# A change to a kernel

A Trainium2 kernel in raw Bass. Each change is traced through the code before it is run; then its result is given, and at the end why.

## The inputs

From the reference program:

~~~python
D_MODEL = 2048
BATCH = 1
SEQ = 512
DEPTH = 2
DEC_BATCH = 8
DEC_SEQ = 1
PAST_LEN = 2048
PAGE_SIZE = 128
GROUP_W = D_MODEL // 4
MIX_W = 4 * GROUP_W
A_HEADS = 4
A_HD = GROUP_W // A_HEADS
IDX_HEADS = 8
IDX_DIM = 64
TOPK_MAX = 256
Q_BLOCK = 128
R_HEADS = 4
R_DV = GROUP_W // R_HEADS
R_DK = R_DV // 2
R_QK = R_HEADS * R_DK
ROPE_BASE = 10000.0
M_HEADS = 4
M_DV = GROUP_W // M_HEADS
M_DK = M_DV // 2
M_QK = M_HEADS * M_DK
CONV_W = 4
G_HEADS = 4
G_DV = GROUP_W // G_HEADS
G_DK = G_DV // 2
G_QK = G_HEADS * G_DK
G_LOWRANK = 16
G_TAU = 16.0
CHUNK = 128
PLE_DIM = 256
EPS = 1e-6
N_IN = sum(w for _, w in IN_SPLITS)
kernel_name = 'hybrid_dsa_retention_mlstm_gla_step'
take_rows = jax.vmap(lambda a, i: a[i])
~~~

The reference program's inputs, by name, type and shape:

~~~text
x_prompt: float32 [1, 512, 2048]
x_sample: float32 [8, 1, 2048]
cache_k: float32 [2, 160, 128, 4, 128]
cache_v: float32 [2, 160, 128, 4, 128]
cache_kidx: float32 [2, 160, 128, 64]
page_table: int32 [8, 16]
state_ret: float32 [2, 8, 4, 64, 128]
state_mlstm_c: float32 [2, 8, 4, 128, 64]
state_mlstm_n: float32 [2, 8, 4, 64]
state_mlstm_m: float32 [2, 8, 4]
state_mlstm_conv: float32 [2, 8, 3, 512]
state_gla: float32 [2, 8, 4, 64, 128]
p_prompt: float32 [2, 1, 512, 256]
p_sample: float32 [2, 8, 1, 256]
norm_g: float32 [2, 2048]
w_in: float32 [2, 2048, 7776]
conv_w: float32 [2, 4, 512]
conv_b: float32 [2, 512]
m_igate_b: float32 [2, 4]
m_fgate_b: float32 [2, 4]
gla_wg2: float32 [2, 16, 256]
gla_bg2: float32 [2, 256]
ret_norm_g: float32 [2, 512]
mlstm_norm_g: float32 [2, 512]
gla_norm_g: float32 [2, 512]
w_out: float32 [2, 2048, 2048]
ple_w: float32 [2, 256, 2048]
ple_gate_w: float32 [2, 2048, 2048]
final_g: float32 [2048]
~~~

## The kernel

This version passes the check below. Parts that the changes do not touch are left out, as marked.

~~~python
import math
from contextlib import ExitStack
import concourse.bass as bass
import numpy as np
from concourse import mybir
from concourse.alu_op_type import AluOpType as ALU
F32 = mybir.dt.float32
F32R = mybir.dt.float32r
I32 = mybir.dt.int32
U32 = mybir.dt.uint32
ACT = mybir.ActivationFunctionType
AX = mybir.AxisListType
P = 128
D = 2048
KB = D // P
T = 512
B = 8
N = T + B
HALF = N // 2
TH, BH = T // 2, B // 2
DEPTH = 2
H = 4
GW = 512
DK, DV = 64, 128
C = 128
NCH = T // C
PLE = 256
PAGES, PAGE = 16, 128
PAST = PAGES * PAGE
POOL = 160
TOPK_P = 128
TOPK_S = 256
IH, ID = 8, 64
EPS = 1e-6
NEG = -1e30
# ... lines 36 to 40 left out
ROWS, _r = {}, 0
for _n in ("a_iq", "a_ik", "gates", "a_q", "a_k", "a_v", "a_z", "r_q", "r_k", "r_v", "r_z",
           "m_q", "m_k", "m_v", "m_z", "m_o", "g_q", "g_k", "g_v", "g_z"):
    ROWS[_n] = _r
    _r += {"a_ik": P, "gates": P}.get(_n, dict(SPLITS).get(_n, 0))
NU = _r
TI = NU // P
TO = D // P
GATE_ROW = {"g_lr": 0, "m_i": 32, "m_f": 64, "a_iw": 96}
assert TI % 2 == 0 and TO % 2 == 0
TILES = TI + 2 * TO + 2
KH = KB // 2
IN_ITEMS = 2 * TI
# ... lines 54 to 64 stand in the diff
for _c in range(T // C):
    PLAN += [(f"M{_c}.in", 1), (f"M{_c}.more", 0), (f"M{_c}.out", 1)]
PLAN += [("Ms.num", 2), ("Ms.normed", 0), ("in end", IN_ITEMS), ("G.logit", 2)]
for _c in range(T // C):
    PLAN += [(f"G{_c}.ready", 1), (f"G{_c}.in", 1), (f"G{_c}.out", 1)]
PLAN += [("Gs.state", 1), ("Gs.normed", 0), ("out end", TO)]
# ... lines 71 to 80 stand in the diff
        US[_n] = _r
        _w = 1 if _n in ("a_ik", "gates") else 4
# ... lines 83 to 107 left out
def tables():
    f = np.float32
    def table(where, width, **parts):
# ... lines 111 to 121 left out
    con = table(CON, NCON, ident=np.eye(P), ones=np.ones((P, P)), tri=q >= s, pen=np.where(q <= s, 0, NEG),
                gam=np.exp(g), expand=np.repeat(np.eye(B), H, 1), starts=np.tile(np.arange(PAGES) * PAGE, (P, 1)),
                delta=np.tile((np.arange(P)[:, None] // PAGES == np.arange(B)), (1, IH)) * (IH ** -0.5 * ID ** -0.5))
# ... lines 125 to 134 left out
    def step(self, name):
        if self.known:
            assert self.order[self.n % len(self.order)] == name, (name, self.order[self.n % len(self.order)])
        elif name not in self.order:
            self.order.append(name)
        self.n += 1
        return 1
    def at(self, layer, name):
        return layer * len(self.order) + (self.order.index(name) + 1 if self.known else 1)
def trunk(nc, ins, outs, order):
    known = bool(order)
    with ExitStack() as ctx:
        def sb(name, shape, dt=F32):
            return ctx.enter_context(nc.sbuf_tensor(name, shape, dt))
        def sem(name):
            return ctx.enter_context(nc.semaphore(name))
# ... lines 151 to 161 left out
        gat = sb("gat", [P, 2, HALF])
        ut = sb("ut", [P, TI, 2, BH])
        vn, att, on, tA, tB = (sb(x, [P, 512]) for x in ("vn", "att", "on", "tA", "tB"))
        kn, qi = sb("kn", [P, 256]), sb("qi", [P, 256])
        st = [sb(f"st{x}", [P, 4 * DV]) for x in "rmg"]
        nst = sb("nst", [P, H])
        gr = sb("gr", [P, 2, 2, HALF])
        ik = gr[:, 0]
        gcs = sb("gcs", [P, 24])
# ... lines 171 to 176 left out
        pg = sb("pg", [P, 8], I32)
        sm = sb("sm", [P, 48])
        eps = sb("eps", [P, 1])
        gp = [ctx.enter_context(nc.psum_tensor(f"gp{s}", [P, 2, 512], F32)) for s in range(2)]
        pA, pB, pC, pD = (ctx.enter_context(nc.psum_tensor(x, [P, 512], F32)) for x in ("pA", "pB", "pC", "pD"))
        def cn(name, rows=P):
            lo, hi = CON[name]
            return con[0:rows, lo:hi]
# ... lines 185 to 187 left out
        def flat(i, width=2048, rows=P):
            return slot[i][0:rows].rearrange("p a j t -> p (a j t)")[:, 0:width]
        ident = cn("ident")
        wide = lambda i: slot[i].rearrange("p a j t -> p a (j t)")
# ... lines 192 to 199 left out
        o32 = att[0:H * B, 3 * DK:3 * DK + DV]
# ... lines 201 to 212 stand in the diff
        q4, k4, v4 = (st[0][0:H * B, P * i:P * i + P] for i in range(3))
        logits = st[1][0:H * B, 0:TOPK_S + 1]
# ... lines 215 to 222 left out
        def bcast(ap, axis, shape):
            return ap.unsqueeze(axis).to_broadcast(shape)
# ... lines 225 to 228 left out
        emptied = [sem(f"tile_emptied{q}") for q in range(2)]
        stored = [sem(f"u_stored{s}") for s in range(2)]
        sig_done = [sem(f"gate_sigmoid{s}") for s in range(2)]
        s_in, s_par, s_y = sem("inputs_landed"), sem("params_landed"), sem("y_stored")
        s_ple = sem("ple_landed")
        eps_set, zeroed = sem("eps_set"), sem("zeroed")
        pe_done, act_done, dve_done = sem("pe_steps_done"), sem("act_steps_done"), sem("dve_steps_done")
        pe_at, act_at, dve_at = (Steps(order.setdefault(x, []), known) for x in ("pe", "act", "dve"))
        pe_done_last, act_done_last, dve_done_last = sem("pe_last_steps"), sem("act_last_steps"), sem("dve_last_steps")
        pe_last, act_last, dve_last = (Steps(order.setdefault(x, []), known) for x in ("pe_last", "act_last", "dve_last"))
# ... lines 239 to 246 stand in the diff
        ret_stored, ret_sample_stored, mix_stored = sem("ret_stored"), sem("ret_sample_stored"), sem("mix_stored")
        mlstm_conv_stored, mlstm_stored, mlstm_sample_stored = (sem(x) for x in (
            "mlstm_conv_stored", "mlstm_stored", "mlstm_sample_stored"))
        mlstm_kq_stored, mlstm_gates_stored = sem("mlstm_kq_stored"), sem("mlstm_gates_stored")
        gla_stored, gla_sample_stored, scores_stored = sem("gla_stored"), sem("gla_sample_stored"), sem("scores_stored")
        rows_stored = [sem(f"rows{i}_stored") for i in range(2)]
        NROWS = [(len(US_GROUPS) + 1) // 2, len(US_GROUPS) // 2]
# ... lines 254 to 269 left out
            def upto(self, point):
                end = min(PLAN_END[point] + self.shift, self.limit)
                if end > self.pos:
                    run(self.eng, self.pos, end, self.serve(self.L))
                    self.pos = end
# ... lines 275 to 279 left out
        u, usr, mix = outs["u"], ins["usr"], ins["mix"]
        u_tiles = lambda L, name, n: u[L * TI + ROWS[name] // P:L * TI + ROWS[name] // P + n].rearrange("a p n -> p a n")
        def u_stored(eng, L, tiles=TI):
            for q in range(2):
                eng.wait_ge(stored[q], 16 * (L * (TI // 2) + (tiles + 1 - q) // 2) + 16)
        @block.sync
# ... lines 286 to 291 stand in the diff
                if multiplied:
# ... lines 293 to 307 left out
            ahead = Window(sp, serve, 4, 2 * FREE_TILES + 4, IN_ITEMS + TO + 2)
# ... lines 309 to 319 left out
                sp.dma_start(slot[0][:].rearrange("p a j t -> p a (j t)"), u_tiles(L, "r_q", 4)).then_inc(ret_landed, 16)
# ... lines 321 to 324 left out
                sp.dma_start(slot[2][:].rearrange("p a j t -> p a (j t)"), u_tiles(L, "r_v", 4)).then_inc(ret_landed, 16)
# ... lines 326 to 344 left out
                    sp.dma_start(wide(0)[:, :, 3 + TH * half:3 + TH * half + TH], u_tiles(L, "m_q", 4)[:, :, HALF * half:HALF * half + TH]).then_inc(mlstm_landed, 16)
# ... lines 346 to 386 left out
            def gla(L):
                u_stored(sp, L)
                sp.wait_ge(dve_done, dve_at.at(L, "Ms.gated"))
                for i, name in ((0, "g_q"), (1, "g_v"), (2, "g_z")):
                    sp.dma_start(wide(i), u_tiles(L, name, 4)).then_inc(gla_landed, 16)
                ahead.upto("G3.out")
                sp.wait_ge(dve_done, dve_at.at(L, "G3.gated"))
                sp.dma_start(flat(4), ins["s_gla"][L]).then_inc(gla_state_landed, 16)
                rows_of_v(L, gla_state_landed, "g_v", 5)
                store_state(L, gla_stored, "gla_p", st[2])
                ahead.upto("Gs.state")
# ... lines 398 to 437 stand in the diff
                sp.wait_ge(mix_stored, 16 * (MIXES * L + 1))
# ... lines 439 to 441 left out
            def rows(L, *groups):
                for g in groups:
                    sp.wait_ge(act_done, act_at.at(L, f"rows{g}"))
                    lo, n = US_START[g], len(US_GROUPS[g]) * P
                    sp.dma_start(usr[L, :, lo:lo + n], (tA, tB)[g % 2][0:B, 0:n]).then_inc(rows_stored[g % 2], 16)
            for t in range(2):
                w_in_tile(0, t)
            for L in range(DEPTH):
                if L:
                    sp.wait_ge(dve_done, dve_at.at(L - 1, "h_gated"))
                sp.dma_start(par[:, :], ins["par"][L]).then_inc(s_par, 16)
                with sp.Fori(2, FREE_TILES + 2) as t:
# ... lines 454 to 463 stand in the diff
                gla(L)
                sp.wait_ge(dve_done, dve_at.at(L, "Gs.gated"))
                sp.wait_ge(gla_sample_stored, 16 * (L + 1))
                sp.dma_start(slot[5][:, 0:2], ins["p"][L]).then_inc(s_ple, 16)
# ... lines 468 to 489 left out
        def _(pool):
# ... lines 491 to 500 left out
                return lambda p, o, within_in: cut_low(o % 2, p * 2 + (L * TILES + o // 2))
# ... lines 502 to 516 stand in the diff
                for n in range(16):
                    if n % 4 == 0:
                        pool.wait_ge(dve_done, dve_at.at(L, f"As.k{n // 4}"))
                    gather(values_gathered[n // 4], L, gathered(n), ins["cache_v"], rowi[:, n % 2 * B + n // 2:n % 2 * B + n // 2 + 1])
# ... lines 521 to 526 stand in the diff
                cuts.begin(L)
                dsa(L)
# ... lines 529 to 536 left out
        def _(act):
# ... lines 538 to 560 left out
            cuts = Window(act, serve, 2, 2 * FREE_TILES + 2, IN_ITEMS + TO + 2)
# ... lines 562 to 566 left out
            def rows(L, *groups):
                for g in groups:
                    n = len(US_GROUPS[g]) * P
                    act.wait_ge(pe_done, pe_at.at(L, f"rows{g}"))
                    if L or g >= 2:
                        act.wait_ge(rows_stored[g % 2], 16 * (L * NROWS[g % 2] + g // 2))
                    act.activation((tA, tB)[g % 2][0:B, 0:n], (pA, pB)[g % 2][0:B, 0:n], ACT.Copy).then_inc(act_done, act_at.step(f"rows{g}"))
# ... lines 574 to 621 left out
            def gla(L):
# ... lines 623 to 629 left out
                for c in range(NCH):
# ... lines 631 to 646 left out
                    act.activation(vn[:, :], pA[:, :], ACT.Copy).then_inc(act_done, act_at.step(f"G{c}.kv"))
# ... lines 648 to 650 left out
                for k in range(2):
                    last = act.activation(kn[:, B * k:B * k + B].rearrange("p (j b) -> p j b", j=2), slot[3][:, k, :, TH:HALF], ACT.Exp)
                last.then_inc(act_done, act_at.step("Gs.ea"))
# ... lines 654 to 659 stand in the diff
                for c in range(NCH):
                    act.wait_ge(pe_done, pe_at.at(L, f"A.v{c}"))
                    act.activation(vT(c), (pA, pB)[c % 2][:, :], ACT.Copy).then_inc(act_done, act_at.step(f"A.v{c}"))
                act.activation(slot[3], slot[3], ACT.Silu)
                act.wait_ge(rows_stored[0], 16 * (NROWS[0] * L + 3))
                act.wait_ge(rows_stored[1], 16 * (NROWS[1] * L + 2))
                for c in range(NCH):
# ... lines 667 to 688 left out
                    exp(3)
# ... lines 690 to 707 stand in the diff
            for L in range(DEPTH):
# ... lines 709 to 719 left out
                with act.Fori(0, FREE_TILES // 2) as p:
                    for q in range(2):
                        for s in range(2):
# ... lines 723 to 729 stand in the diff
                rows(L, 6)
# ... lines 731 to 734 left out
                for s in range(2):
                    act.wait_ge(consumed[s], L * TILES + TI + 1)
# ... lines 737 to 762 left out
                def gates(p, cuts=2):
# ... lines 764 to 783 left out
        @block.tensor
# ... lines 785 to 791 stand in the diff
                for k in range(KH):
# ... lines 793 to 813 left out
            tiles = Window(pe, serve, 0, 2 * FREE_TILES)
# ... lines 815 to 820 left out
            def turn_heads(L, tag, n=H, rows=P):
                pe.wait_ge(dve_done, dve_at.at(L, tag + ".normed"))
                for a in range(n):
                    last = pe.transpose(pC[:, a * P:a * P + rows], on[0:rows, a * DV:a * DV + DV], ident[0:rows, 0:rows])
# ... lines 825 to 831 stand in the diff
                    last.then_inc(pe_done, pe_at.step(f"rows{g}"))
            def head_rows(head):
                return slice((head % 2) * DK, (head % 2) * DK + DK)
            def retention(L):
                tiles.upto("R.load")
                pe.wait_ge(ret_landed, 16 * 8 * (L + 1))
                pe.wait_ge(dve_done, dve_at.at(L, "R.rope"))
# ... lines 839 to 937 left out
            def gla(L):
# ... lines 939 to 945 left out
                for c in range(NCH):
# ... lines 947 to 965 left out
                    recurrent_out(L, f"G{c}", st[2])
# ... lines 967 to 974 stand in the diff
                    pe.transpose(pC[:, c * P:c * P + P], gat[:, j, x], ident)
# ... lines 976 to 986 left out
                for c in range(NCH):
# ... lines 988 to 995 left out
                    for a in range(H + 1):
# ... lines 997 to 1006 left out
                        if a:
# ... lines 1008 to 1011 left out
                            last.then_inc(pe_done, pe_at.step(f"A{c}.pt{b}"))
                            pe.wait_ge(act_done, act_at.at(L, f"A{c}.pt{b}"))
                            for k in range(c + 1):
# ... lines 1015 to 1051 stand in the diff
                    last = pe.transpose(pA[0:H * B, x * P:x * P + P], lg[:, x * H * B:x * H * B + H * B], ident)
                last.then_inc(pe_done, pe_at.step("As.lt"))
# ... lines 1054 to 1069 left out
            for L in range(DEPTH):
                sumsq(pe_done, pe_at, act_done, act_at, L)
                pe.wait_ge(dve_done, dve_at.at(L, "in.low"))
                with pe.Fori(0, FREE_TILES // 2) as p:
# ... lines 1074 to 1086 stand in the diff
                tiles.upto("in end")
# ... lines 1088 to 1112 left out
                pe.wait_ge(dve_done, dve_at.at(L, "gate.low"))
                with pe.Fori(0, TO // 2) as p:
                    for q in range(2):
                        pe.wait_ge(emptied[q], p + (L * EMPTIED + EMPTIED - TO // 2 + 1))
                        for s in range(2):
                            half_tile(q, s, p * 2 + (L * TILES + GATE_USE + q), KH * s, s == 0, s == 1)
# ... lines 1119 to 1125 stand in the diff
                    t = p * 4 + (o - IN_ITEMS)
                    dve.wait_ge(consumed[o % 2], use + 2)
                    hk = h[:, t:t + 1] if isinstance(t, int) else h[:, bass.ds(t, 1)]
                    dve.tensor_tensor(hk, hk, gp[o % 2][:, :, 0:HALF].unsqueeze(1), ALU.add).then_inc(emptied[o % 2], 1)
                return add
            adds = Window(dve, serve, -1, IN_ITEMS)
            def low(L, tag, blocks, step):
# ... lines 1133 to 1229 left out
            def mlstm(L):
# ... lines 1231 to 1246 left out
                t0 = ROWS["m_q"] // P
# ... lines 1248 to 1362 left out
            def gla(L):
# ... lines 1364 to 1422 left out
                for k in range(2):
                    dve.tensor_tensor(sv[:, :, k], sv[:, :, k], bcast(kn[:, B * k:B * k + B], 2, [P, B, DV]), ALU.mult)
# ... lines 1425 to 1433 stand in the diff
                dve.tensor_copy(iwt, pC[:, :].rearrange("p (c r) -> p c r", c=NCH)[:, :, GATE_ROW["a_iw"]:GATE_ROW["a_iw"] + IH]).then_inc(dve_done, dve_at.step("A.iw"))
                dve.wait_ge(act_done, act_at.at(L, "A.v3"))
                for c in range(NCH):
# ... lines 1437 to 1449 left out
                        dve.tensor_tensor(score[:, C * c:w], score[:, C * c:w], cn("pen"), ALU.add)
# ... lines 1451 to 1470 left out
                    pen = penal[:, 0:w] if c else cn("pen")
# ... lines 1472 to 1481 left out
                    def share(a):
# ... lines 1483 to 1486 left out
                        dve.tensor_scalar(p, p, sm[:, 12 + a:13 + a], None, ALU.mult).then_inc(dve_done, dve_at.step(f"A{c}.p{a}"))
                    for f, a in ((top, 0), (top, 1), (share, 0), (share, 1), (top, 2), (top, 3), (share, 2), (share, 3)):
                        f(a)
                    dve.wait_ge(pe_done, pe_at.at(L, f"A{c}.pv3"))
# ... lines 1491 to 1566 stand in the diff
                dve.tensor_reduce(sm[0:H * B, 0:1], st[0][0:H * B, 384:512], AX.X, ALU.add)
                dve.wait_ge(q_landed, 16 * 8 * (L + 1))
# ... lines 1569 to 1580 left out
                pen = tB[0:H * B, 0:TOPK_S + 1]
# ... lines 1582 to 1598 left out
                for j in range(2):
                    z = slot[3][:, :, j, TH:HALF]
# ... lines 1601 to 1606 stand in the diff
                dve.drain()
                for k in range(KB):
                    dve.scalar_tensor_tensor(sl[:, k], h[:, k], pr("norm", k, k + 1), ub[0][:, :, :], ALU.mult, ALU.mult).then_inc(dve_done, dve_at.step(f"scaled{k}"))
# ... lines 1610 to 1615 stand in the diff
                low(L, "out", out_blocks, "out.low")
# ... lines 1617 to 1655 left out
def lay_out(a):
    con, rtab, mtab = tables()
    off, at = {}, 0
# ... lines 1659 to 1671 left out
    def put(name, x, rows=P):
        par[:, :rows, PAR[name][0]:PAR[name][1]] = x.reshape(DEPTH, rows, -1)
    tiles = lambda x: x.reshape(DEPTH, -1, P).transpose(0, 2, 1)
# ... lines 1675 to 1685 left out
    rows = lambda p, s: np.concatenate([p.reshape(T, -1), s.reshape(B, -1)])
    conv = a["state_mlstm_conv"].reshape(DEPTH, B, 3, 4, P).transpose(0, 4, 3, 2, 1)
    pt = a["page_table"]
# ... lines 1689 to 1714 left out
SCRATCH = {"mix": (P, 8, N), "usr": (DEPTH, B, NUS), "kq": (DEPTH, B, 512), "gsc": (DEPTH, 3, H, B), "scores": (DEPTH, P, P)}
# ... lines 1716 to 1718 left out
    def rows(name, width):
        t = np.stack([token_major(u[i, ROWS[name]:ROWS[name] + width].reshape(-1, P if width >= P else width, 2, HALF)) for i in range(DEPTH)])
        return t[:, :T], t[:, T:]
# ... lines 1722 to 1739 left out
def program(arrays, order, nc):
    ins = {k: nc.dram_tensor(f"in_{k}", v.shape, mybir.dt.from_np(v.dtype), kind="ExternalInput").ap()
           for k, v in arrays.items()}
    ins |= {k: nc.dram_tensor(f"tmp_{k}", v, F32, kind="Internal").ap() for k, v in SCRATCH.items()}
    outs = {k: nc.dram_tensor(f"out_{k}", v, F32, kind="ExternalOutput").ap() for k, v in OUTS.items()}
# ... lines 1745 to 1755 left out
~~~

## The check

Each version is built for the chip and then run in the instruction-level simulator with its race detector on. The run must end, and the outputs must be finite and agree with the reference within bounds. A version can fail by a data race, a semaphore race, a deadlock, NaN or inf, wrong values, a read of memory that it has not written, or a refusal by the build. The simulator fills memory that was never written with NaN and refuses most reads of bytes that still belong to an earlier tile.

## Change 1, to the kernel above

~~~diff
--- before.py
+++ after.py
@@ -54,11 +54,12 @@
 PLE_USE = (IN_ITEMS + TO) // 2
 GATE_USE = PLE_USE + 2 + TO // 2
 EMPTIED = TI // 2 + TO // 2 + 1 + TO // 2 + TO // 2
-FREE_TILES = ROWS["r_q"] // P
-PLAN = [("in", 0), ("A.load", 2)]
+GROUP_TILES = {"A": ROWS["r_q"] // P, "R": ROWS["m_q"] // P, "M": ROWS["g_q"] // P}
+FREE_TILES = ROWS["a_q"] // P
+PLAN = [("in", 2), ("As.scores", 0), ("As.idx", 44), ("A.load", 2)]
 for _c in range(T // C):
     PLAN += ([(f"A{_c}.chosen", 1 + _c)] if _c else []) + [(f"A{_c}.b", 1)]
-PLAN += [("As.scores", 1), ("As.idx", 36), ("As.rows", 6), ("As.lt", 1), ("As.pt", 1), ("R.load", 4)]
+PLAN += [("As.rows", 6), ("As.lt", 1), ("As.pt", 1), ("R.load", 4)]
 for _c in range(T // C):
     PLAN += [(f"R{_c}.in", 1), (f"R{_c}.out", 1)]
 PLAN += [("Rs.state", 1), ("Rs.normed", 0), ("M.tiles", 0), ("M.kq", 4)]
@@ -71,10 +72,10 @@
 PLAN_END, _at = {}, 2 * FREE_TILES
 for _name, _n in PLAN:
     _at = min(_at + _n, IN_ITEMS + (TO if _name[0] == "G" else 0)) if _name != "out end" else IN_ITEMS + TO + 1
-    _at = max(_at, {"As.pt": 2 * ROWS["m_q"] // P, "M.tiles": 2 * ROWS["g_q"] // P}.get(_name, 0))
+    _at = max(_at, {"As.idx": 2 * GROUP_TILES["A"] + 1, "As.pt": 2 * GROUP_TILES["R"], "M.tiles": 2 * GROUP_TILES["M"] + 1}.get(_name, 0))
     PLAN_END[_name] = _at
 US, US_GROUPS, US_START, _r = {}, [], [], 0
-for _names in (("a_q",), ("a_k",), ("a_v",), ("a_iq",), ("a_ik", "gates"), ("r_v",), ("m_o",), ("g_v",)):
+for _names in (("a_iq",), ("a_ik", "gates"), ("a_q",), ("a_k",), ("a_v",), ("r_v",), ("m_o",), ("g_v",)):
     US_START.append(_r)
     US_GROUPS.append([])
     for _n in _names:
@@ -201,12 +202,12 @@
         c32 = att[0:H * B, 3 * DK + DV:3 * DK + DV + 16]
         score, work, penal, tie = (flat(4)[:, T * i:T * i + T] for i in range(4))
         vT = lambda k: flat(5)[:, k * GW:k * GW + GW]
-        iwt = qi[:, 0:NCH * IH].rearrange("p (c i) -> p c i", c=NCH)
+        iwt = kn[:, 0:NCH * IH].rearrange("p (c i) -> p c i", c=NCH)
         iqs, iww, lg, wcol = (kn[:, 64 * i:64 * i + 64] for i in range(4))
         page_score = qi[:, P:2 * P]
         all_score = flat(2, 2080)[0:B, 0:PAST + 1]
         grf = gr[:, :, :, :].rearrange("p x j t -> p (x j t)")
-        idxf, idxu = grf[0:B, 0:TOPK_S], grf[0:B, TOPK_S:TOPK_S + 8].bitcast(U32)
+        idxf, idxu = grf[0:B, 0:TOPK_S], grf[0:B, TOPK_S:TOPK_S + 32].bitcast(U32)
         table, step = grf[:, 512:640].bitcast(I32), grf[:, 640:768]
         idxt, rowi = grf[:, 784:800], gcs[:, 8:24].bitcast(I32)
         iq8, ik8, iw8 = st[1][0:B, :], st[2][0:B, 0:ID], st[2][0:B, ID:ID + IH]
@@ -239,8 +240,8 @@
         ret_landed, ret_state_landed, ret_vrows_landed = sem("ret_landed"), sem("ret_state_landed"), sem("ret_vrows_landed")
         mlstm_landed, mlstm_rows_landed, mlstm_c_landed = sem("mlstm_landed"), sem("mlstm_rows_landed"), sem("mlstm_c_landed")
         gla_landed, gla_state_landed, mix_landed = sem("gla_landed"), sem("gla_state_landed"), sem("mix_landed")
-        dsa_landed, dsa_rows_landed, scores_landed, q_landed = (sem(x) for x in (
-            "dsa_landed", "dsa_rows_landed", "scores_landed", "q_landed"))
+        dsa_landed, dsa_rows_landed, index_rows_landed, scores_landed, q_landed = (sem(x) for x in (
+            "dsa_landed", "dsa_rows_landed", "index_rows_landed", "scores_landed", "q_landed"))
         kidx_gathered = [sem(f"kidx_gathered{i}") for i in range(2)]
         keys_gathered = [sem(f"keys_gathered{i}") for i in range(4)]
         values_gathered = [sem(f"values_gathered{i}") for i in range(4)]
@@ -286,6 +287,7 @@
         def _(sp):
             sp.dma_start(con[:, :], ins["con"]).then_inc(s_in, 16)
             sp.dma_start(h[:, :, :, :], ins["x"]).then_inc(s_in, 16)
+            sp.dma_start(pg[:, 0:1], ins["pages_col"]).then_inc(s_in, 16)
             def weights(s, use, src, multiplied=False):
                 sp.wait_ge(hi_cut[s], use + 1)
                 sp.wait_ge(lo_cut[s], use + 1)
@@ -398,40 +400,46 @@
                 sp.wait_ge(dve_done, dve_at.at(L, "Gs.state"))
                 sp.dma_start(outs["gla_s"][L], flat(4)).then_inc(gla_sample_stored, 16)
                 ahead.upto("out end")
-            def dsa(L):
-                if L:
-                    sp.wait_ge(gla_sample_stored, 16 * L)
-                u_stored(sp, L, FREE_TILES)
-                sp.dma_start(gat[:, :, :].rearrange("p j t -> p (j t)"), u[L * TI + ROWS["gates"] // P]).then_inc(dsa_landed, 16)
-                for i, name in ((0, "a_iq"), (1, "a_q"), (2, "a_k"), (3, "a_z"), (4, "a_v")):
-                    sp.dma_start(wide(i), u_tiles(L, name, 4)).then_inc(dsa_landed, 16)
-                sp.dma_start(gr[:, 0].rearrange("p j t -> p (j t)"), u[L * TI + ROWS["a_ik"] // P]).then_inc(dsa_landed, 16)
+            def index(L):
                 if L:
                     sp.wait_ge(ret_stored, 16 * 2 * L)
                     sp.wait_ge(mlstm_stored, 16 * 5 * L)
                     sp.wait_ge(gla_stored, 16 * 2 * L)
+                for q in range(2):
+                    sp.wait_ge(rows_stored[q], 16 * (NROWS[q] * L + 1))
+                sp.dma_start(iq8, usr[L, :, US["a_iq"]:US["a_iq"] + 512]).then_inc(index_rows_landed, 16)
+                sp.dma_start(ik8, usr[L, :, US["a_ik"]:US["a_ik"] + ID]).then_inc(index_rows_landed, 16)
+                x = US["gates"] + GATE_ROW["a_iw"]
+                sp.dma_start(iw8, usr[L, :, x:x + IH]).then_inc(index_rows_landed, 16)
+                for b in range(B):
+                    sp.dma_start(wcol[b * PAGES:b * PAGES + PAGES, 0:IH], usr[L, b, x:x + IH].partition_broadcast(PAGES)).then_inc(index_rows_landed, 16)
+                sp.dma_start(table, ins["pages"].rearrange("b p -> (b p)").partition_broadcast(P)).then_inc(index_rows_landed, 16)
+                ahead.upto("As.scores")
+                sp.wait_ge(dve_done, dve_at.at(L, "As.s15"))
+                sp.dma_start(ins["scores"][L], page_score).then_inc(scores_stored, 16)
+                sp.wait_ge(scores_stored, 16 * 1 * (L + 1))
+                sp.dma_start(all_score[:, 0:PAST], ins["scores"][L].rearrange("(b p) t -> b (p t)", b=B)).then_inc(scores_landed, 16)
+            def dsa(L):
+                if L:
+                    sp.wait_ge(gla_sample_stored, 16 * L)
+                ahead.upto("As.idx")
+                u_stored(sp, L, GROUP_TILES["A"])
+                sp.dma_start(gat[:, :, :].rearrange("p j t -> p (j t)"), u[L * TI + ROWS["gates"] // P]).then_inc(dsa_landed, 16)
+                for i, name in ((0, "a_iq"), (1, "a_q"), (3, "a_z"), (4, "a_v"), (2, "a_k")):
+                    if i == 2:
+                        sp.wait_ge(dve_done, dve_at.at(L, "As.rows"))
+                    sp.dma_start(wide(i), u_tiles(L, name, 4)).then_inc(dsa_landed, 16)
+                sp.dma_start(gr[:, 0].rearrange("p j t -> p (j t)"), u[L * TI + ROWS["a_ik"] // P]).then_inc(dsa_landed, 16)
+                rows(L, 2, 3, 4)
                 sp.wait_ge(rows_stored[0], 16 * (NROWS[0] * L + 3))
                 sp.wait_ge(rows_stored[1], 16 * (NROWS[1] * L + 2))
                 for a in range(H):
                     for dst, name in ((q4, "a_q"), (k4, "a_k"), (v4, "a_v")):
                         sp.dma_start(st[0][a:H * B:H, dst_col(name)], usr[L, :, US[name] + P * a:US[name] + P * a + P]).then_inc(dsa_rows_landed, 16)
-                sp.dma_start(iq8, usr[L, :, US["a_iq"]:US["a_iq"] + 512]).then_inc(dsa_rows_landed, 16)
-                sp.dma_start(ik8, usr[L, :, US["a_ik"]:US["a_ik"] + ID]).then_inc(dsa_rows_landed, 16)
-                x = US["gates"] + GATE_ROW["a_iw"]
-                sp.dma_start(iw8, usr[L, :, x:x + IH]).then_inc(dsa_rows_landed, 16)
-                for b in range(B):
-                    sp.dma_start(wcol[b * PAGES:b * PAGES + PAGES, 0:IH], usr[L, b, x:x + IH].partition_broadcast(PAGES)).then_inc(dsa_rows_landed, 16)
-                sp.dma_start(pg[:, 0:1], ins["pages_col"]).then_inc(dsa_rows_landed, 16)
                 ahead.upto("A3.b")
                 sp.wait_ge(dve_done, dve_at.at(L, "A3.gated"))
-                sp.dma_start(table, ins["pages"].rearrange("b p -> (b p)").partition_broadcast(P)).then_inc(scores_landed, 16)
-                ahead.upto("As.scores")
-                sp.wait_ge(dve_done, dve_at.at(L, "As.s15"))
-                sp.dma_start(ins["scores"][L], page_score).then_inc(scores_stored, 16)
                 for b in range(B):
                     sp.dma_start(q_all(b), usr[L, b, US["a_q"]:US["a_q"] + GW].partition_broadcast(P)).then_inc(q_landed, 16)
-                sp.wait_ge(scores_stored, 16 * 1 * (L + 1))
-                sp.dma_start(all_score[:, 0:PAST], ins["scores"][L].rearrange("(b p) t -> b (p t)", b=B)).then_inc(scores_landed, 16)
                 ahead.upto("As.pt")
                 sp.wait_ge(dve_done, dve_at.at(L, "As.gated"))
                 sp.dma_start(mix[:, 4:8], wide(3)).then_inc(mix_stored, 16)
@@ -454,10 +462,12 @@
                     w_in_tile(L, t)
                 ahead.begin(L)
                 ahead.upto("in")
-                rows(L, 0, 1, 2, 3, 4)
+                rows(L, 0, 1)
+                index(L)
                 dsa(L)
                 rows(L, 5)
                 retention(L)
+                ahead.upto("M.tiles")
                 rows(L, 6)
                 mlstm(L)
                 rows(L, 7)
@@ -502,15 +512,15 @@
             cuts = Window(pool, serve, 2, 2 * FREE_TILES + 2, IN_ITEMS + TO + 2)
             def gather(group, L, dst, src, rows):
                 pool.indirect_dma_start(dst, None, src, bass.IndirectOffsetOnAxis(ap=rows, axis=0)).then_inc(group, 16)
+            def gather_kidx(L, x):
+                gather(kidx_gathered[x % 2], L, flat(x % 2), ins["cache_kidx"], pg[:, 1 + x:2 + x])
             def dsa(L):
+                cuts.upto("in")
+                for x in (2, 3):
+                    pool.wait_ge(pe_done, pe_at.at(L, f"As.t{4 * x - 5}"))
+                    gather_kidx(L, x)
                 cuts.upto("A3.b")
                 pool.wait_ge(dve_done, dve_at.at(L, "A3.gated"))
-                for x in range(4):
-                    if x >= 2:
-                        pool.wait_ge(pe_done, pe_at.at(L, f"As.t{4 * x - 5}"))
-                    gather(kidx_gathered[x % 2], L, flat(x % 2), ins["cache_kidx"], pg[:, 1 + x:2 + x])
-                cuts.upto("As.idx")
-                pool.wait_ge(dve_done, dve_at.at(L, "As.rows"))
                 for n in range(16):
                     gather(keys_gathered[n // 4], L, gathered(n), ins["cache_k"], rowi[:, n % 2 * B + n // 2:n % 2 * B + n // 2 + 1])
                 cuts.upto("As.rows")
@@ -521,6 +531,9 @@
             for s in range(2):
                 cut_low(s, 0)
             for L in range(DEPTH):
+                pool.wait_ge(dve_done, dve_at.at(L, "in.low"))
+                for x in range(2):
+                    gather_kidx(L, x)
                 with pool.Fori(1, FREE_TILES + 1) as t:
                     for s in range(2):
                         cut_low(s, t + L * TILES)
@@ -654,6 +667,13 @@
                 cuts.upto("Gs.state")
                 root(L, "Gs", "Gs", H * B, 1)
                 cuts.upto("out end")
+            def index(L):
+                for g in range(16):
+                    act.wait_ge(pe_done, pe_at.at(L, f"As.t{g}"))
+                    if g >= 2:
+                        act.wait_ge(pe_done, pe_at.at(L, f"As.m{g - 2}"))
+                    act.activation((vn, on)[g % 2][:, :], (pA, pB)[g % 2][:, :], ACT.Copy).then_inc(act_done, act_at.step(f"As.kt{g}"))
+                cuts.upto("As.idx")
             def dsa(L):
                 cuts.upto("A.load")
                 act.wait_ge(dsa_landed, 16 * 7 * (L + 1))
@@ -690,18 +710,13 @@
                     turned(2)
                     cuts.upto(f"A{c}.b")
                     turned(3)
-                for g in range(16):
-                    act.wait_ge(pe_done, pe_at.at(L, f"As.t{g}"))
-                    if g >= 2:
-                        act.wait_ge(pe_done, pe_at.at(L, f"As.m{g - 2}"))
-                    act.activation((vn, on)[g % 2][:, :], (pA, pB)[g % 2][:, :], ACT.Copy).then_inc(act_done, act_at.step(f"As.kt{g}"))
                 cuts.upto("As.rows")
                 act.wait_ge(dve_done, dve_at.at(L, "As.max"))
                 act.activation(logits, logits, ACT.Exp, bias=sm[0:H * B, 1:2], accum_out=sm[0:H * B, 2:3]).then_inc(act_done, act_at.step("As.e"))
                 act.wait_ge(pe_done, pe_at.at(L, "As.pt"))
                 act.activation(kn[:, 0:64], pA[:, 0:64], ACT.Copy).then_inc(act_done, act_at.step("As.pt"))
                 cuts.upto("As.pt")
-            act.wait_ge(s_in, 32)
+            act.wait_ge(s_in, 48)
             act.wait_ge(eps_set, 1)
             for s in range(2):
                 cut_high(s, 0)
@@ -723,7 +738,10 @@
                             cut_high(s, p * 2 + (L * TILES + q + 1))
                         store_u(L, q, p, p * 2 + q)
                 cuts.begin(L)
-                rows(L, 0, 1, 2, 3, 4)
+                cuts.upto("in")
+                rows(L, 0, 1)
+                index(L)
+                rows(L, 2, 3, 4)
                 dsa(L)
                 rows(L, 5)
                 retention(L)
@@ -785,7 +803,7 @@
         def _(pe):
             for s in range(2):
                 pe.sem_inc(consumed[s], 1)
-            pe.wait_ge(s_in, 32)
+            pe.wait_ge(s_in, 48)
             def half_tile(q, s, use, k0, start, stop):
                 pe.wait_ge(hi_cut[s], use + 2)
                 pe.wait_ge(lo_cut[s], use + 2)
@@ -825,7 +843,7 @@
                 last.then_inc(pe_done, pe_at.step(tag + ".turned"))
             def rows(L, *groups):
                 for g in groups:
-                    if g in (2, 3, 4):
+                    if g in (3, 4):
                         pe.wait_ge(act_done, act_at.at(L, f"rows{g - 2}"))
                     for i, t in enumerate(US_GROUPS[g]):
                         last = pe.transpose((pA, pB)[g % 2][0:B, i * P:i * P + P], ut[:, t].rearrange("p j b -> p (j b)"), ident)
@@ -967,8 +985,40 @@
                     tiles.upto(f"G{c}.out")
                     turn_heads(L, f"G{c}")
                 sample_out(L, "Gs", 4)
+            def index(L):
+                pe.wait_ge(dve_done, dve_at.at(L, "As.iqs"))
+                def scores(g):
+                    pe.wait_ge(act_done, act_at.at(L, f"As.kt{g}"))
+                    if g:
+                        pe.wait_ge(dve_done, dve_at.at(L, f"As.s{g - 1}"))
+                    for i in range(4):
+                        for e, bank in enumerate((pC, pD)):
+                            r = slice(e * ID, e * ID + ID)
+                            last = pe.matmul(bank[:, g % 2 * 256 + i * 64:g % 2 * 256 + i * 64 + 64], (vn, on)[g % 2][r, i * P:i * P + P],
+                                             iqs[r, :], start=True, stop=True)
+                    last.then_inc(pe_done, pe_at.step(f"As.m{g}"))
+                for g in range(16):
+                    if g % 4 == 0:
+                        pe.wait_ge(kidx_gathered[g // 4 % 2], 16 * (2 * L + g // 8 + 1))
+                    if g >= 2:
+                        pe.wait_ge(act_done, act_at.at(L, f"As.kt{g - 2}"))
+                    for i in range(4):
+                        x = g % 4 * 512 + i * P
+                        last = pe.transpose((pA, pB)[g % 2][:, i * P:i * P + P], flat(g // 4 % 2)[:, x:x + P], ident)
+                    last.then_inc(pe_done, pe_at.step(f"As.t{g}"))
+                    if g:
+                        scores(g - 1)
+                scores(15)
+                tiles.upto("As.scores")
+                tiles.upto("As.idx")
+                pe.wait_ge(dve_done, dve_at.at(L, "As.idx"))
+                for x in range(2):
+                    last = pe.transpose(pA[:, x * B:x * B + B], idxf[:, x * P:x * P + P], ident[0:B, 0:B])
+                last.then_inc(pe_done, pe_at.step("As.tr"))
+                pe.wait_ge(dve_done, dve_at.at(L, "As.rows"))
             def dsa(L):
                 tiles.upto("A.load")
+                pe.wait_ge(act_done, act_at.at(L, "rows4"))
                 pe.wait_ge(dsa_landed, 16 * 7 * (L + 1))
                 for c in range(NCH):
                     j, x = cols(c)
@@ -1015,37 +1065,9 @@
                                 last = pe.matmul(pC[:, b * C:b * C + C], vT(k)[:, b * DV:b * DV + DV], (vn, on)[b % 2][:, k * C:k * C + C],
                                                  start=(k == 0), stop=(k == c))
                             last.then_inc(pe_done, pe_at.step(f"A{c}.pv{b}"))
-                pe.wait_ge(dve_done, dve_at.at(L, "As.iqs"))
                 pe.wait_ge(dve_done, dve_at.at(L, "A3.gated"))
-                def scores(g):
-                    pe.wait_ge(act_done, act_at.at(L, f"As.kt{g}"))
-                    if g:
-                        pe.wait_ge(dve_done, dve_at.at(L, f"As.s{g - 1}"))
-                    for i in range(4):
-                        for e, bank in enumerate((pC, pD)):
-                            r = slice(e * ID, e * ID + ID)
-                            last = pe.matmul(bank[:, g % 2 * 256 + i * 64:g % 2 * 256 + i * 64 + 64], (vn, on)[g % 2][r, i * P:i * P + P],
-                                             iqs[r, :], start=True, stop=True)
-                    last.then_inc(pe_done, pe_at.step(f"As.m{g}"))
-                for g in range(16):
-                    if g % 4 == 0:
-                        pe.wait_ge(kidx_gathered[g // 4 % 2], 16 * (2 * L + g // 8 + 1))
-                    if g >= 2:
-                        pe.wait_ge(act_done, act_at.at(L, f"As.kt{g - 2}"))
-                    for i in range(4):
-                        x = g % 4 * 512 + i * P
-                        last = pe.transpose((pA, pB)[g % 2][:, i * P:i * P + P], flat(g // 4 % 2)[:, x:x + P], ident)
-                    last.then_inc(pe_done, pe_at.step(f"As.t{g}"))
-                    if g:
-                        scores(g - 1)
-                scores(15)
-                tiles.upto("As.scores")
-                tiles.upto("As.idx")
-                pe.wait_ge(dve_done, dve_at.at(L, "As.idx"))
-                for x in range(2):
-                    pe.transpose(pA[:, x * B:x * B + B], idxf[:, x * P:x * P + P], ident[0:B, 0:B])
                 pe.matmul(pB[0:H * B, 0:TOPK_S], cn("expand", B), qi[0:B, 0:TOPK_S], start=True, stop=True)
-                pe.matmul(pB[0:H * B, TOPK_S:TOPK_S + 1], cn("expand", B), sm[0:B, 40:41], start=True, stop=True).then_inc(pe_done, pe_at.step("As.tr"))
+                pe.matmul(pB[0:H * B, TOPK_S:TOPK_S + 1], cn("expand", B), sm[0:B, 40:41], start=True, stop=True).then_inc(pe_done, pe_at.step("As.pen"))
                 tiles.upto("As.rows")
                 pe.wait_ge(dve_done, dve_at.at(L, "As.k3"))
                 for x in range(2):
@@ -1074,13 +1096,20 @@
                     for q in range(2):
                         in_tile(L, q, p)
                 tiles.begin(L)
-                rows(L, 0, 1, 2, 3, 4)
+                tiles.upto("in")
+                for q in range(2):
+                    pe.wait_ge(emptied[q], L * EMPTIED + FREE_TILES // 2 + 1)
+                rows(L, 0, 1)
+                index(L)
+                rows(L, 2, 3, 4)
                 dsa(L)
                 pe.wait_ge(dve_done, dve_at.at(L, "As.gated"))
                 rows(L, 5)
                 retention(L)
                 pe.wait_ge(dve_done, dve_at.at(L, "Rs.gated"))
                 tiles.upto("M.tiles")
+                for q in range(2):
+                    pe.wait_ge(emptied[q], L * EMPTIED + GROUP_TILES["M"] // 2 + 1)
                 rows(L, 6)
                 mlstm(L)
                 pe.wait_ge(dve_done, dve_at.at(L, "Ms.gated"))
@@ -1119,7 +1148,7 @@
             sumsq(pe_done_last, pe_last, act_done_last, act_last, 0)
         @block.vector
         def _(dve):
-            dve.wait_ge(s_in, 32)
+            dve.wait_ge(s_in, 48)
             def serve(L):
                 def add(p, o, within_in):
                     use = p * 2 + (L * TILES + o // 2)
@@ -1425,9 +1454,77 @@
                 dve.drain()
                 dve.tensor_tensor(sv, sv, vb, ALU.add).then_inc(dve_done, dve_at.step("Gs.state"))
                 sample_norm(L, "Gs", slot[2], False)
+            LOW = -3e38
+            def index(L):
+                dve.wait_ge(index_rows_landed, 16 * 12 * (L + 1))
+                for q in range(2):
+                    dve.wait_ge(rows_stored[q], 16 * (NROWS[q] * L + 1))
+                t0 = ROWS["a_iq"] // P
+                for r in range(2):
+                    for e in range(2):
+                        dve.tensor_copy(iqs[r * ID:r * ID + ID].rearrange("p (a e b) -> p a e b", e=2, b=B)[:, :, e],
+                                        ut[e * ID:e * ID + ID, t0:t0 + 4].rearrange("p a j b -> p a (j b)"))
+                dve.tensor_tensor(iww.rearrange("p (i b) -> p i b", b=B), cn("delta").rearrange("p (i b) -> p i b", b=B),
+                                  bcast(wcol[:, 0:IH], 2, [P, IH, B]), ALU.mult)
+                dve.drain().then_inc(dve_done, dve_at.step("As.iqs"))
+                dve.tensor_tensor(iq8.rearrange("p (i d) -> p i d", i=IH), iq8.rearrange("p (i d) -> p i d", i=IH),
+                                  bcast(ik8, 1, [B, IH, ID]), ALU.mult)
+                dve.drain()
+                dots = st[2][0:B, 72:80]
+                dve.tensor_reduce(dots, iq8.rearrange("p (i d) -> p i d", i=IH), AX.X, ALU.add)
+                dve.drain()
+                dve.scalar_tensor_tensor(dots, dots, 0.0, iw8, ALU.max, ALU.mult)
+                dve.drain()
+                dve.tensor_reduce(st[2][0:B, 80:81], dots, AX.X, ALU.add)
+                dve.drain()
+                dve.tensor_scalar(all_score[:, PAST:PAST + 1], st[2][0:B, 80:81], (IH * ID) ** -0.5, None, ALU.mult)
+                for g in range(16):
+                    dve.wait_ge(pe_done, pe_at.at(L, f"As.m{g}"))
+                    t = (tA, tB)[g % 2]
+                    for e, bank in enumerate((pC, pD)):
+                        dve.scalar_tensor_tensor(t[:, 256 * e:256 * e + 256].rearrange("p (i n) -> p i n", i=4),
+                                                 bank[:, g % 2 * 256:g % 2 * 256 + 256].rearrange("p (i n) -> p i n", i=4), 0.0,
+                                                 bcast(iww, 1, [P, 4, 64]), ALU.max, ALU.mult)
+                    dve.drain()
+                    dve.tensor_reduce(page_score[:, 8 * g:8 * g + 8].rearrange("p (i e) -> p e i", e=2),
+                                                t[:, :].rearrange("p (e i n) -> p e i n", e=2, i=4), AX.X, ALU.add).then_inc(dve_done, dve_at.step(f"As.s{g}"))
+                dve.wait_ge(scores_landed, 16 * (L + 1))
+                m8 = gcs[0:B, 0:8]
+                with dve.Fori(0, TOPK_S // 32) as i:
+                    for j in range(4):
+                        dve.max(m8, all_score)
+                        dve.drain()
+                        dve.max_index(idxu[:, j * 8:j * 8 + 8], m8, all_score)
+                        dve.match_replace(all_score, m8, all_score, LOW)
+                        dve.drain()
+                    dve.tensor_copy(idxf[:, bass.ds(i * 32, 32)], idxu)
+                dve.drain()
+                pidx = qi[0:B, 0:TOPK_S]
+                dve.tensor_scalar(pidx, idxf, float(PAST), NEG, ALU.is_equal, ALU.mult)
+                dve.drain()
+                dve.tensor_reduce(sm[0:B, 41:42], pidx, AX.X, ALU.min)
+                dve.tensor_scalar(idxf, idxf, float(PAST - 1), None, ALU.min)
+                dve.drain()
+                dve.tensor_scalar(sm[0:B, 40:41], sm[0:B, 41:42], 0.0, NEG, ALU.is_equal, ALU.mult).then_inc(dve_done, dve_at.step("As.idx"))
+                dve.tensor_scalar(tB[:, 0:P], table, float(PAGE), None, ALU.mult)
+                dve.drain()
+                old, new = tB[:, 0:P].rearrange("p (b i) -> p b i", b=B), step.rearrange("p (b i) -> p b i", b=B)
+                dve.tensor_copy(new[:, :, 0:1], old[:, :, 0:1])
+                dve.scalar_tensor_tensor(new[:, :, 1:PAGES], old[:, :, 1:PAGES], -float(PAGE), old[:, :, 0:PAGES - 1], ALU.add, ALU.subtract)
+                dve.wait_ge(pe_done, pe_at.at(L, "As.tr"))
+                dve.tensor_copy(idxt, pA[:, 0:2 * B])
+                dve.drain()
+                passed = tB[:, 256:512].rearrange("p (n i) -> p n i", i=PAGES)
+                dve.tensor_tensor(passed, bcast(idxt, 2, [P, 2 * B, PAGES]), bcast(cn("starts"), 1, [P, 2 * B, PAGES]), ALU.is_ge)
+                dve.drain()
+                dve.tensor_tensor(tB[:, 256:512].rearrange("p (x n) -> p x n", x=2), tB[:, 256:512].rearrange("p (x n) -> p x n", x=2),
+                                  bcast(step, 1, [P, 2, P]), ALU.mult)
+                dve.drain()
+                dve.tensor_reduce(sm[:, 0:2 * B], passed, AX.X, ALU.add)
+                dve.drain()
+                dve.scalar_tensor_tensor(rowi, sm[:, 0:2 * B], float(L * POOL * PAGE), idxt, ALU.add, ALU.add).then_inc(dve_done, dve_at.step("As.rows"))
             def dsa(L):
-                LOW = -3e38
-                m8, count, left = gcs[:, 0:8], gcs[:, 8:9], gcs[:, 9:10]
+                m8, count, left = gcs[:, 0:8], sm[:, 42:43], sm[:, 43:44]
                 dve.wait_ge(pe_done, pe_at.at(L, "A.v3"))
                 dve.wait_ge(rows_stored[0], 16 * (NROWS[0] * L + 3))
                 dve.wait_ge(rows_stored[1], 16 * (NROWS[1] * L + 2))
@@ -1491,76 +1588,8 @@
                     j, x = cols(c)
                     z = slot[3][:, :, j, x]
                     dve.tensor_tensor(z, pC[:, :].rearrange("p (a t) -> p a t", a=4), z, ALU.mult).then_inc(dve_done, dve_at.step(f"A{c}.gated"))
-                    if c == 0:
-                        dve.wait_ge(dsa_rows_landed, 16 * 24 * (L + 1))
-                        page = sm[:, 40:41]
-                        dve.tensor_copy(page, pg[:, 0:1])
-                        t0 = ROWS["a_iq"] // P
-                        for r in range(2):
-                            for e in range(2):
-                                dve.tensor_copy(iqs[r * ID:r * ID + ID].rearrange("p (a e b) -> p a e b", e=2, b=B)[:, :, e],
-                                                ut[e * ID:e * ID + ID, t0:t0 + 4].rearrange("p a j b -> p a (j b)"))
-                        dve.tensor_tensor(iww.rearrange("p (i b) -> p i b", b=B), cn("delta").rearrange("p (i b) -> p i b", b=B),
-                                          bcast(wcol[:, 0:IH], 2, [P, IH, B]), ALU.mult)
-                        dve.drain()
-                        for x in range(4):
-                            dve.tensor_scalar(pg[:, 1 + x:2 + x], page, 4.0, float(4 * POOL * L + x), ALU.mult, ALU.add)
-                        dve.drain().then_inc(dve_done, dve_at.step("As.iqs"))
-                dve.tensor_tensor(iq8.rearrange("p (i d) -> p i d", i=IH), iq8.rearrange("p (i d) -> p i d", i=IH),
-                                  bcast(ik8, 1, [B, IH, ID]), ALU.mult)
-                dve.drain()
-                dots = st[2][0:B, 72:80]
-                dve.tensor_reduce(dots, iq8.rearrange("p (i d) -> p i d", i=IH), AX.X, ALU.add)
-                dve.drain()
-                dve.scalar_tensor_tensor(dots, dots, 0.0, iw8, ALU.max, ALU.mult)
-                dve.drain()
-                dve.tensor_reduce(st[2][0:B, 80:81], dots, AX.X, ALU.add)
-                dve.drain()
-                dve.tensor_scalar(all_score[:, PAST:PAST + 1], st[2][0:B, 80:81], (IH * ID) ** -0.5, None, ALU.mult)
-                for g in range(16):
-                    dve.wait_ge(pe_done, pe_at.at(L, f"As.m{g}"))
-                    t = (tA, tB)[g % 2]
-                    for e, bank in enumerate((pC, pD)):
-                        dve.scalar_tensor_tensor(t[:, 256 * e:256 * e + 256].rearrange("p (i n) -> p i n", i=4),
-                                                 bank[:, g % 2 * 256:g % 2 * 256 + 256].rearrange("p (i n) -> p i n", i=4), 0.0,
-                                                 bcast(iww, 1, [P, 4, 64]), ALU.max, ALU.mult)
-                    dve.drain()
-                    dve.tensor_reduce(page_score[:, 8 * g:8 * g + 8].rearrange("p (i e) -> p e i", e=2),
-                                                t[:, :].rearrange("p (e i n) -> p e i n", e=2, i=4), AX.X, ALU.add).then_inc(dve_done, dve_at.step(f"As.s{g}"))
-                dve.wait_ge(scores_landed, 16 * 2 * (L + 1))
-                m8 = gcs[0:B, 0:8]
-                with dve.Fori(0, TOPK_S // 8) as i:
-                    dve.max(m8, all_score)
-                    dve.drain()
-                    dve.max_index(idxu, m8, all_score)
-                    dve.match_replace(all_score, m8, all_score, LOW)
-                    dve.drain()
-                    dve.tensor_copy(idxf[:, bass.ds(i * 8, 8)], idxu)
-                dve.drain()
-                pidx = qi[0:B, 0:TOPK_S]
-                dve.tensor_scalar(pidx, idxf, float(PAST), NEG, ALU.is_equal, ALU.mult)
-                dve.drain()
-                dve.tensor_reduce(sm[0:B, 41:42], pidx, AX.X, ALU.min)
-                dve.tensor_scalar(idxf, idxf, float(PAST - 1), None, ALU.min)
-                dve.drain()
-                dve.tensor_scalar(sm[0:B, 40:41], sm[0:B, 41:42], 0.0, NEG, ALU.is_equal, ALU.mult).then_inc(dve_done, dve_at.step("As.idx"))
-                dve.tensor_scalar(tB[:, 0:P], table, float(PAGE), None, ALU.mult)
-                dve.drain()
-                old, new = tB[:, 0:P].rearrange("p (b i) -> p b i", b=B), step.rearrange("p (b i) -> p b i", b=B)
-                dve.tensor_copy(new[:, :, 0:1], old[:, :, 0:1])
-                dve.scalar_tensor_tensor(new[:, :, 1:PAGES], old[:, :, 1:PAGES], -float(PAGE), old[:, :, 0:PAGES - 1], ALU.add, ALU.subtract)
-                dve.wait_ge(pe_done, pe_at.at(L, "As.tr"))
-                dve.tensor_copy(idxt, pA[:, 0:2 * B])
-                dve.drain()
-                passed = tB[:, 256:512].rearrange("p (n i) -> p n i", i=PAGES)
-                dve.tensor_tensor(passed, bcast(idxt, 2, [P, 2 * B, PAGES]), bcast(cn("starts"), 1, [P, 2 * B, PAGES]), ALU.is_ge)
-                dve.drain()
-                dve.tensor_tensor(tB[:, 256:512].rearrange("p (x n) -> p x n", x=2), tB[:, 256:512].rearrange("p (x n) -> p x n", x=2),
-                                  bcast(step, 1, [P, 2, P]), ALU.mult)
-                dve.drain()
-                dve.tensor_reduce(sm[:, 0:2 * B], passed, AX.X, ALU.add)
-                dve.drain()
-                dve.scalar_tensor_tensor(rowi, sm[:, 0:2 * B], float(L * POOL * PAGE), idxt, ALU.add, ALU.add).then_inc(dve_done, dve_at.step("As.rows"))
+                dve.wait_ge(dsa_rows_landed, 16 * 12 * (L + 1))
+                dve.wait_ge(pe_done, pe_at.at(L, "As.pen"))
                 dve.tensor_copy(tB[0:H * B, 0:TOPK_S + 1], pB[0:H * B, 0:TOPK_S + 1])
                 dve.tensor_tensor(st[0][0:H * B, 384:512], q4, k4, ALU.mult)
                 dve.drain()
@@ -1601,6 +1630,11 @@
                     last = dve.tensor_tensor(z, iww[:, H * B + 16 * j:H * B + 16 * j + 16].rearrange("p (b a) -> p a b", b=BH), z, ALU.mult)
                 last.then_inc(dve_done, dve_at.step("As.gated"))
             for L in range(DEPTH):
+                page = sm[:, 40:41]
+                dve.tensor_copy(page, pg[:, 0:1])
+                dve.drain()
+                for x in range(4):
+                    dve.tensor_scalar(pg[:, 1 + x:2 + x], page, 4.0, float(4 * POOL * L + x), ALU.mult, ALU.add)
                 dve.wait_ge(act_done, act_at.at(L, "rms"))
                 dve.reciprocal(ub[0][:, :, :], ub[0][:, :, :])
                 dve.wait_ge(s_par, 16 * (L + 1))
@@ -1610,6 +1644,7 @@
                 dve.drain()
                 low(L, "in", [(k, sl[:, k]) for k in range(KB)], "in.low")
                 adds.begin(L)
+                index(L)
                 dsa(L)
                 retention(L)
                 mlstm(L)
~~~

### Trace

1. Hunks in order.
- Constants: `FREE_TILES` becomes `ROWS["a_q"] // P`, `GROUP_TILES` is new, and `PLAN` and `PLAN_END` change.
- `US_GROUPS`: a_iq and a_ik/gates become groups 0 and 1.
- Views: `iwt` moves from `qi` to `kn`; `idxu` grows from 8 to 32 columns.
- Semaphores: `index_rows_landed` is new; `s_in` now counts 48.
- SP: new `index(L)`, a reduced `dsa`, and an added `ahead.upto("M.tiles")`.
- Pool: the first two key-index gathers move before the free loop.
- ACT: `As.kt` moves into `index`.
- PE: `index`, two waits on `emptied`, and a split into `As.tr` and `As.pen`.
- DVE: `index`, `count`/`left` in `sm`, `pg` computed at layer start, and top-k unrolled by four.

2. Plan arithmetic. The a_iq, a_ik and gates rows are 4+1+1 tiles, so `FREE_TILES` is 6 and the free loops run three pairs. Groups A, R and M end at tiles 22, 34 and 50, with TI = 62. Plan ends: in 14, As.scores 14, As.idx 58 (its floor is 45), A.load 60, A3.b 73, As.rows 79, As.pt 81, R.load 85, Rs.normed 94, M.tiles max(94, 101) = 101.

3. Are tiles 0..5 in `ut` before PE transposes groups 0 and 1? PE waits `emptied[q], L * EMPTIED + FREE_TILES // 2 + 1`, that is 4 at L=0. The gate loop's wait, `EMPTIED - TO // 2 + 1` at p=0, has the same one-above-count form. So 4 means three emptied tiles on each side, which ACT's printed free loop supplies. Groups 2..4 read tiles 6..17. PE has by then passed item 57, which is tile 28. That closes the order.

4. Does the opening block? The PE `in` items are 12 and 13 (tile 6). The free loops cut tile 6. ACT and Pool then run `cuts.upto("in")`, items 14 and 15 with shift 2. SP has loaded to item 16 in its loop and goes to 18. Each cut of 14 needs only PE's item 12, which PE runs before `rows`. No cycle appears.

5. Index row loads. SP waits for rows 0 and 1 in `rows_stored`, then issues 3 loads, 8 broadcasts and the table: 12. DVE waits `16 * 12 * (L + 1)`, which agrees. `dsa_rows_landed` gets 4*3 = 12, also as awaited. `scores_landed` now gets one load per layer against `16 * (L + 1)`. Each wait asks for the full total, so no partial DMA count can meet it, the hazard the Trainium skill's DMA page describes.

6. `pg`. SP loads column 0 under `s_in`; DVE waits 48, copies it to `sm[:, 40:41]`, drains, and writes columns 1..4. Pool gathers only after `in.low`, later on DVE and past a drain. At L=1 DVE rewrites `pg` after layer 0's gathers: `kidx_gathered` reached PE, then DVE through `As.m`. Offsets 4*page + 640*L + x are as before.

7. Gathers into `flat(0)` and `flat(1)`. x=2 waits `As.t3`, x=3 waits `As.t7`; PE reads `flat(0)` for g=0..3 and `flat(1)` for g=4..7. PE's wait is 16*(2L+1) at g=0 and 16*(2L+2) at g=8. The later increment on a semaphore starts only after the earlier wait was met, so there is no semaphore race.

8. Could SP's a_iq and a_q loads overwrite gathered keys? SP `index` waits `As.s15`, which follows `As.m15` and hence `As.t15`. Slot 2 holds `all_score`; a_k goes there only after `dve_at.at(L, "As.rows")`. The `gr[:, 0]` load follows that wait in program order too, so `idxf`, `idxu` and the table columns 512:520 are dead by then.

9. The unrolled top-k. Trip 0: j=0 writes `idxu[:, 0:8]`, j=3 writes 24:32, and a drain precedes the copy to `idxf[:, 0:32]`. Trip 4 writes 128:160, trip 7 writes 224:256. The next trip's `max_index` comes behind another `max` and drain. `idxu` is columns 256:288 of `grf`, below the table at 512. Eight trips of four are 256 values.

10. What must live from `index` through the prompt chunks: `pidx` in `qi`, `sm[0:B, 40:41]` and `rowi` in `gcs[:, 8:24]`. `iwt` leaves `qi` for `kn[:, 0:32]`, over `iqs`; PE's last read of `iqs` is m15, before `As.rows`. `count` and `left` leave `gcs[:, 8:10]`, which would have hit `rowi`; they take `sm` 42 and 43, inside 48. Any use of column 40 or of `qi` in omitted chunk lines cannot be seen.

11. PSUM pA and pB. `As.t0` follows `As.iqs`, which follows ACT's copies of rows 0 and 1. `As.tr` writes pA after `scores(15)` has waited for kt15. DVE reads pA, then signals `As.rows`, and PE waits for that before rows2 writes pA. rows3 waits rows1, rows4 waits rows2, and PE `dsa` waits `rows4`, the last ACT copy. For tA and tB, ACT's rows2 comes through PE after `As.rows`, so DVE is finished with them.

12. Is there a cycle around `As.idx`? PE runs items up to 57; ACT, past kt15, cuts to 59 and stores up to tile 27; SP, past the score load, loads to 61. Pool, past gather 3, starts towards 74 and may stall near 62, but owes nothing else until `A3.gated`. SP then needs 22 stored tiles, fewer than 28. PE's A.load end of 60 needs cuts of 58 and 59, which ACT has made. SP's `rows(L, 2, 3, 4)` precedes its A3.b loads, and ACT and PE reach those rows without them. The order holds.

13. `M.tiles`. PE runs to item 100 and waits for `GROUP_TILES["M"] // 2 + 1` = 26 per side: tiles 48 and 49 emptied. By the free loop's pattern ACT stores tile 49 at about item 101, and its M.tiles end is 103. SP loads to 105 through the added line. In ACT's main loop `rows(L, 6)` follows `retention(L)` directly, so the cuts past 96 must come at the end of ACT's `retention`. Those lines are left out. In the old plan M.tiles equalled Rs.normed at 117, so stopping at the earlier name would then have been harmless. Nothing printed shows that it stops early.

14. `As.pen`. PE waits `A3.gated`, reads `qi` and `sm`, and writes pB; DVE waits `As.pen` before copying pB. Its second matmul starts in the same bank, but the Trainium skill's PSUM page says the first-matmul flag clears bits, not data, so columns 0:256 survive.

15. Weighing. No printed line gives a fault. The residual doubts are a missing M.tiles cut on ACT (a hang) and hidden overlap of `qi` or `sm` column 40. The riskiest new access, a_k loaded over `all_score`, is closed by SP's `As.rows` wait. The forecast is a pass.

Verdict before the run: it passes the check (chance of passing: 68 in 100).

### Result

The version passed the check.

## Why change 1 passed

A near version failed with a data race:

~~~text
RaceCondition: Single-core race (core 0)
READ(ut) without proper synchronization with prior op WRITE(ut) which is Activation instruction #375, but this READ is only synchronized with Activation instructions through #372.
Prior Instruction I-2781 : ACT Activation out=[dt.float32@ut_set+384:[[496, 128], [1, 8]]] in=[dt.float32@gp0_set+256:[[1024, 128], [512, 2], [1, 4]], 0, 1, 0] func=ActivationFunctionType.Copy  update:S[tile_emptied0]++1
[cut]
~~~

From that version to this one:

~~~diff
--- before.py
+++ after.py
@@ -73,5 +73,5 @@
 for _name, _n in PLAN:
     _at = min(_at + _n, IN_ITEMS + (TO if _name[0] == "G" else 0)) if _name != "out end" else IN_ITEMS + TO + 1
-    _at = max(_at, {"As.idx": 2 * GROUP_TILES["A"] + 1, "As.pt": 2 * GROUP_TILES["R"], "M.tiles": 2 * GROUP_TILES["M"]}.get(_name, 0))
+    _at = max(_at, {"As.idx": 2 * GROUP_TILES["A"] + 1, "As.pt": 2 * GROUP_TILES["R"], "M.tiles": 2 * GROUP_TILES["M"] + 1}.get(_name, 0))
     PLAN_END[_name] = _at
 US, US_GROUPS, US_START, _r = {}, [], [], 0
@@ -1109,4 +1109,6 @@
                 pe.wait_ge(dve_done, dve_at.at(L, "Rs.gated"))
                 tiles.upto("M.tiles")
+                for q in range(2):
+                    pe.wait_ge(emptied[q], L * EMPTIED + GROUP_TILES["M"] // 2 + 1)
                 rows(L, 6)
                 mlstm(L)
~~~

The weakest place is `rows(L, 6)`, which transposes the `m_o` tiles, 46 to 49, out of `ut`. ACT copies them there, and each copy increments `emptied`. In the old plan PE had multiplied to an end of 117 by then. The smaller `FREE_TILES` and the new `PLAN` bring `Rs.normed` to 94, so `M.tiles` ends at its floor.

In the near version that floor is 100, and the last item, 99, belongs to tile 49. PE had issued the products, but nothing made it wait for ACT's last copies. The message names the write `ut_set+384`. At 8 elements a tile this is tile 48, read from `gp0_set` with an update of `tile_emptied0`; the read was synchronised only through Activation #372, not #375. The printed part of the message leaves the reader unnamed; the wait that the passing version adds stands on PE directly before `rows(L, 6)`, which transposes tile 48.

The passing version waits `L * EMPTIED + GROUP_TILES["M"] // 2 + 1`: 26 on each side at layer 0, or 25 tiles plus one initial count, as in the gate loop's form. That covers tiles 48 and 49. The floor of 101 moves the windows of PE, ACT and SP one item on, likely so that ACT reaches the last copy before its own `rows(L, 6)`, where it waits for PE; not run separately. The deciding rule comes from the message: a read must be ordered after the write's completion. The wait is in the code.

On a chip. No chip run of this version is shown, and a pass in the simulator leaves that open.

The trace in hindsight. Step 13 comes nearest: its plan ends (94, 101, 117) and its wait of 26 recount correctly. It tested that wait only for a hang, though, and never said which read it guards: tiles 46 to 49 in `rows(L, 6)`. The final weighing ranks another access as riskiest. Step 3 did see the same need for tiles 0 to 5.

Step 13's ACT cut and "about item 101" rest on left-out lines; so does step 3's order for tiles 6 to 17, since the `emptied` waits of PE's `in` tiles are not printed. Step 10 leaves column 40 and `qi` open. The pass settles the feared hang and those overlaps for the simulated run only.

To carry over. When a plan of interleaved work is shortened, list each consumer that had been protected only by the plan running far ahead, and check that it is ordered after the copy's completion, not merely after the products have been issued.
